# A change to a kernel

A Trainium2 kernel in raw Bass. Each change is traced through the code before it is run; then its result is given, and at the end why.

## The inputs

From the reference program:

~~~python
D_MODEL = 2048
BATCH = 1
SEQ = 256
DEPTH = 2
D_MIX = D_MODEL
GROUP_W = D_MIX // 4
EPS = 1e-6
ROPE_THETA = 10000.0
RET_HEADS = 4
RET_HD = GROUP_W // RET_HEADS
RET_CHUNK = 128
GLA_HEADS = 4
GLA_DK = GROUP_W // 2 // GLA_HEADS
GLA_DV = GROUP_W // GLA_HEADS
GLA_GATE_RANK = 16
GLA_TAU = 16.0
GLA_CHUNK = 64
POOL_GROUPS = 4
POOL_GW = GROUP_W // POOL_GROUPS
POOL_WINDOWS = (2, 4, 8, 16)
MLA_HEADS = 4
MLA_NOPE = 128
MLA_ROPE = 64
MLA_V = GROUP_W // MLA_HEADS
MLA_Q_RANK = D_MODEL // 4
MLA_KV_RANK = D_MODEL // 8
MLA_QBLOCK = 128
SPLIT_SIZES = (
    GROUP_W, GROUP_W, GROUP_W, GROUP_W,
    GLA_HEADS * GLA_DK, GLA_HEADS * GLA_DK, GROUP_W, GROUP_W,
    GLA_GATE_RANK, GLA_GATE_RANK,
    GROUP_W, GROUP_W,
    MLA_Q_RANK, MLA_KV_RANK, MLA_ROPE, GROUP_W,
)
IN_COLS = sum(SPLIT_SIZES)
kernel_name = "bidir_hybrid_headgroup_block"
_drawn_inputs = setup_inputs
def setup_inputs(seed: int = 0) -> dict:
    key = jax.random.key(seed)
    ks = jax.random.split(key, 20)
    f32 = jnp.float32
    def nrm(k, shape, scale):
        return jax.random.normal(k, shape, f32) * scale
    def gain(k, shape):
        return 1.0 + 0.02 * jax.random.normal(k, shape, f32)
    return {
        "x": jax.random.normal(ks[0], (BATCH, SEQ, D_MODEL), f32),
        "norm_g": gain(ks[1], (DEPTH, D_MODEL)),
        "w_in": nrm(ks[2], (DEPTH, D_MODEL, IN_COLS), D_MODEL ** -0.5),
        "ret_norm_g": gain(ks[3], (DEPTH, GROUP_W)),
        "gla_wa2_f": nrm(ks[4], (DEPTH, GLA_GATE_RANK, GLA_HEADS * GLA_DK), GLA_GATE_RANK ** -0.5),
        "gla_ba_f": nrm(ks[5], (DEPTH, GLA_HEADS * GLA_DK), 0.1),
        "gla_wa2_b": nrm(ks[6], (DEPTH, GLA_GATE_RANK, GLA_HEADS * GLA_DK), GLA_GATE_RANK ** -0.5),
        "gla_ba_b": nrm(ks[7], (DEPTH, GLA_HEADS * GLA_DK), 0.1),
        "gla_norm_g": gain(ks[8], (DEPTH, GROUP_W)),
        "pool_w": nrm(ks[9], (DEPTH, POOL_GROUPS, POOL_GW, POOL_GW), POOL_GW ** -0.5),
        "pool_scale": gain(ks[10], (DEPTH, GROUP_W)),
        "mla_q_norm_g": gain(ks[11], (DEPTH, MLA_Q_RANK)),
        "mla_wq_b": nrm(ks[12], (DEPTH, MLA_Q_RANK, MLA_HEADS * (MLA_NOPE + MLA_ROPE)), MLA_Q_RANK ** -0.5),
        "mla_kv_norm_g": gain(ks[13], (DEPTH, MLA_KV_RANK)),
        "mla_wkv_b": nrm(ks[14], (DEPTH, MLA_KV_RANK, MLA_HEADS * (MLA_NOPE + MLA_V)), MLA_KV_RANK ** -0.5),
        "mla_qk_norm_q": gain(ks[15], (DEPTH, MLA_NOPE + MLA_ROPE)),
        "mla_qk_norm_k": gain(ks[16], (DEPTH, MLA_NOPE + MLA_ROPE)),
        "w_out": nrm(ks[17], (DEPTH, D_MIX, D_MODEL), D_MIX ** -0.5),
    }
def setup_inputs(seed=0):
    import zlib
    import numpy as np
    out = dict(_drawn_inputs(seed))
    spreads = {}
    factors = {'ret_norm_g': 7.433,
     'gla_ba_f': 4.872,
     'gla_ba_b': 4.912,
     'gla_norm_g': 7.328,
     'pool_scale': 8.0,
     'mla_q_norm_g': 8.0,
     'mla_kv_norm_g': 8.0,
     'mla_qk_norm_q': 8.0,
     'mla_qk_norm_k': 8.0}
    for name, (base, spread) in spreads.items():
        noise = np.random.default_rng([zlib.crc32(name.encode()), seed]).standard_normal(out[name].shape)
        drawn = base * np.exp(spread * noise) if base else spread * noise
        out[name] = __import__('jax').numpy.asarray(drawn.astype(out[name].dtype))
    for name, factor in factors.items():
        out[name] = (out[name] * factor).astype(out[name].dtype)
    return out
~~~

## The kernel

This version passes the check below. Parts that the changes do not touch are left out, as marked.

~~~python
from contextlib import ExitStack
import concourse.bass as bass
from concourse import mybir
F32 = mybir.dt.float32
F32R = mybir.dt.float32r
I32 = mybir.dt.int32
U16 = mybir.dt.uint16
ALU = mybir.AluOpType
ACT = mybir.ActivationFunctionType
AX_X = mybir.AxisListType.X
P = 128
D_MODEL, SEQ, DEPTH = 2048, 256, 2
MT = SEQ // P
KT = D_MODEL // P
GROUP_W = D_MODEL // 4
HEADS = 4
# ... lines 17 to 31 left out
SLOT = {"D": 0, "B": GT, "A": 2 * GT, "C": 3 * GT}
STAGES = {}
for n_, w_ in (("mq", 512), ("lat", LAT_W), ("mg", 512), ("pv", 512), ("pg", 512), ("gqk", 512),
               ("gv", 512), ("gg", 512), ("rq", 512), ("rk", 512), ("rv", 512), ("rg", 512)):
    STAGES[n_] = (w_, "x", 0, KT, 2)
for i_ in range(2):
    STAGES[f"wq{i_}"] = (2 * QK_W, "y", SLOT["B"], Q_RANK // P, 2)
    STAGES[f"wkv{i_}"] = (512, "y", SLOT["A"], KV_RANK // P, 1)
for i_ in range(4):
    STAGES[f"out{i_}"] = (512, "y", 0, KT, 2)
ORDER = ([("mq", 8), ("lat", 8), ("mg", 8), ("pv", 2), ("wq0", 2), ("pv", 2), ("wq1", 2), ("pv", 2),
          ("wkv0", 2), ("pv", 1), ("wkv1", 2), ("pv", 1)]
         + [(n_, 8) for n_ in ("gqk", "gv", "gg", "rq", "rk", "rv", "rg", "pg")]
         + [("out0", 4), ("out1", 4), ("out0", 2), ("out1", 2), ("out0", 2), ("out1", 2), ("out2", 8), ("out3", 8)])
PAIR = {n_: i_ % 2 for i_, n_ in enumerate(
    ("mq", "lat", "mg", "pv", "gqk", "gv", "gg", "rq", "rk", "rv", "rg", "pg"))}
# ... lines 48 to 67 left out
               ("decay", HEADS * 3 * P), ("rcos", MT * HD // 2), ("rsin", MT * HD // 2),
               ("mcos", MT * ROPE // 2), ("msin", MT * ROPE // 2), ("mnsin", MT * ROPE // 2),
               ("edge", 2 * 4 * POOL_EDGE)):
    CONSTS[n_] = (nc_, w_)
    nc_ += w_
CONST_W = nc_
G_NORM, G_Y, G_QN, G_KVN, G_QK = 0, KT, 2 * KT, 2 * KT + 4, 2 * KT + 6
# ... lines 75 to 81 stand in the diff
class Signal:
    def __init__(self, sem, per_layer, primed, doubled=0, unit=1):
        self.sem, self.per_layer, self.primed, self.doubled, self.unit = sem, per_layer, primed, doubled, unit
    def at(self, l, n):
        extra = self.unit * self.doubled
        return self.sem, l * self.per_layer + (n + self.primed) + (extra if l else min(n, extra))
    def half(self, n):
        return self.sem, self.primed + (2 * n + 1) * self.unit
def build(nc, x_in, stream, mats_in, gains_in, consts_in, out):
    with ExitStack() as ctx:
# ... lines 92 to 118 left out
        turned16 = sb("turned16", [P, 2 * GT, SEQ], U16)
# ... lines 120 to 123 left out
        def area(at, width, pattern=None, **sizes):
            v = work[:, at:at + width]
            return v.rearrange(pattern, **sizes) if pattern else v
        x_sq = area(4096, KT * SEQ, "p (k t) -> p k t", k=KT)
        blank = area(0, P)
        zq = area(0, 1024, "p (m c) -> p m c", m=MT)
# ... lines 130 to 143 left out
        before = area(0, 4 * (SEQ + 2 * POOL_EDGE), "p (g t) -> p g t", g=4)
        window = area(5184, 1024, "p (g t) -> p g t", g=4)
        zb = area(7424, 1024, "p (m a c) -> p m a c", m=MT, a=2)
# ... lines 147 to 161 left out
        v_a = area(6144, 1024, "p (m c) -> p m c", m=MT)
        def halves(words):
            return words.bitcast(U16).rearrange("p (m a c) -> p m a c", m=MT, a=2)
        gate0_row, gate1_row = (g[:].rearrange("p m c -> p (m c)") for g in (gate0, gate1))
        parts_q, parts_h, parts_r, parts_y = (halves(w) for w in (area(4096, 1024), gate1_row, la_all[:],
                                                                  area(2112, 1024)))
        whole_q, whole_r = area(5120, 1024), sums_all[:, 0:1024]
# ... lines 169 to 175 stand in the diff
        chunk_parts = (parts_y, mixed16, mixed16, parts_y)
        delta = whole_d
        cols, cols_d = iter(range(64)), iter(range(1728, 1792))
        def stats(n):
            at = [next(cols) for _ in range(n)][0]
            return stat[:, at:at + n]
        def stats_d(n):
            at = [next(cols_d) for _ in range(n)][0]
            return work[:, at:at + n]
        x_ms, x_rs = stats(MT), stats(MT)
# ... lines 186 to 236 left out
        yD_ready = signal("yD_ready", 8)
        parted, turned = signal("parted", PARTED["out3"]), signal("turned", 32 * len(TURNS))
        whole_ready = signal("whole_ready", len(TURNS))
        yTD_rounded, yTD_ready = signal("yTD_rounded", 4), signal("yTD_ready", 4)
        u_ready, pooled_ready = signal("u_ready", MT), signal("pooled_ready", 4)
        cm_filled, mixed_ready, yC_ready = signal("cm_filled", 2, primed=1), signal("mixed_ready", 2), signal("yC_ready", 1)
        yTC_rounded, yTC_ready = signal("yTC_rounded", 4), signal("yTC_ready", 4)
        zb_ready, v_b_ready = signal("zb_ready", MT), signal("v_b_ready", MT)
# ... lines 245 to 284 left out
        def _(sp):
            def turn_by_dma(l, name, halves, m):
                steps = dict(TURNS)[name]
                sp.wait_ge(*parted.at(l, PARTED[name] - (steps - 1 - m if steps == 2 else 0)))
                if m == 0 and (l or name != "zq"):
                    sp.wait_ge(*whole_ready.at(l, TURN[name] - 1))
                if name in ("p0", "p1"):
                    sp.dma_start_transpose(turned_tile[:, m], halves[:, m]).then_inc(turned.sem, 16)
                else:
                    sp.dma_start_transpose(turned16[:, :, m * P:(m + 1) * P],
                                           halves[:, m].rearrange("p a c -> p (a c)")).then_inc(turned.sem, 16)
            for l in range(DEPTH):
                for j in range(GRANULES):
                    r = j % RING
                    if l == 0 and j < HALVED:
                        if j >= RING:
                            sp.wait_ge(*split[r].at(l, j // RING))
                        for i, sig in enumerate((x_loaded[j].sem, loaded[r].sem)):
                            sp.dma_start(xT[:, 2 * j + i, :], x_in[j // 2, :, 2 * (j % 2) + i]).then_inc(sig, 16)
# ... lines 304 to 312 stand in the diff
                        if j in (at, at + 1):
                            turn_by_dma(l, name, parts, j - at)
                    if l and j == 7:
                        for m in range(MT):
                            turn_by_dma(l - 1, "out3", chunk_parts[3], m)
                    sp.wait_ge(*split[r].at(l, j // RING))
                    sp.dma_start(raw[r][:], stream[l, j // RING, r]).then_inc(loaded[r].sem, 16)
# ... lines 320 to 328 left out
        def _(pe):
# ... lines 330 to 335 left out
            for l in range(DEPTH):
                pos = [0]
                def out_tile(j, t, slots, parts):
                    r = j % RING
                    into = bank[t]
                    for part in parts:
                        for i, slot in enumerate(slots):
                            at = slice(i * 512 + t * P, i * 512 + (t + 1) * P)
                            if part is lo:
# ... lines 345 to 353 left out
                    if lo in parts:
# ... lines 355 to 358 left out
                def last_chunk_granule(j, slots, first):
                    pe.wait_ge(*rounded[j % RING].at(l, j // RING + 1))
                    for t in range(4):
                        if first and t % 2 == 0:
                            pe.wait_ge(*parted.at(l, PARTED["out0"] + t))
# ... lines 364 to 367 left out
                def chunk_granule(j, c, slots):
# ... lines 369 to 372 left out
                    if slots[0] == 0:
                        pe.wait_ge(*(yA_ready.at(l, 8), mixed_ready.at(l, 2), taken[1].at(l, MT * PAIR_USES[1]),
                                     parted.at(l, PARTED["out0"]))[c])
# ... lines 376 to 391 left out
                def granules(upto):
                    for j in range(pos[0], upto):
# ... lines 394 to 408 left out
                        if first and name == "lat" and l:
                            pe.wait_ge(*parted.at(l - 1, PARTED["out2"]))
# ... lines 411 to 456 left out
                granules(12)
# ... lines 458 to 464 left out
                granules(20)
# ... lines 466 to 472 left out
                granules(25)
# ... lines 474 to 480 left out
                                              aT[rows].rearrange("p m t -> p (m t)"), start=True, stop=True)
                        if f:
                            mm.then_inc(la_filled.sem, 1)
                granules(47)
                pe.wait_ge(*q_turned.at(l, 1))
                turn(0, [qr[:, m, 2 * a:2 * a + 2, :].rearrange("p h c -> p (h c)") for a in range(2)
                         for m in range(MT)]).then_inc(tr_filled.sem, 1)
# ... lines 488 to 494 stand in the diff
                        if m == 0 and f == 0:
                            pe.wait_ge(*la_ready.at(l, 2))
                            pe.wait_ge(*qT_ready.at(l, 1))
                            pe.wait_ge(*kT_ready.at(l, 1))
                            pe.wait_ge(*qr_ready.at(l, 2))
                            pe.wait_ge(*kr_ready.at(l, 4))
                        for i, h in enumerate((2 * f, 2 * f + 1)):
                            acc = bank[b][:, i * SEQ:(i + 1) * SEQ]
                            q_hi = yT_hi[:, SLOT["B"] + h, m * P:(m + 1) * P]
                            q_lo = yT_lo[:, SLOT["B"] + h, m * P:(m + 1) * P]
                            k_hi, k_lo = yT_hi[:, SLOT["A"] + h, :], yT_lo[:, SLOT["A"] + h, :]
# ... lines 506 to 508 left out
                            nc.tensor.matmul(acc, yT_hi[:, SLOT["D"] + h, m * P:(m + 1) * P],
                                             yT_hi[:, SLOT["C"] + h, :], start=False, stop=False)
                            mm = nc.tensor.matmul(acc, yT_hi[:, SLOT["D"] + h, m * P:(m + 1) * P],
                                                  yT_lo[:, SLOT["C"] + h, :], start=False, stop=True)
                        mm.then_inc(sd_filled.sem, 1)
                scores_d(0)
                scores_d(1)
                def times_v(m):
                    for h in range(HEADS):
                        for j in range(MT):
                            mm = nc.tensor.matmul(bank[m][:, h * HD:(h + 1) * HD], probsT[m][:, h, j, :],
                                                  kv_sb[:, j, h, NOPE:NOPE + HD],
# ... lines 521 to 531 stand in the diff
                def scores_b(m):
                    for d in range(2):
                        for f in range(2):
                            for i in range(2):
                                rows = slice(64 * i, 64 * i + 64)
                                mm = nc.tensor.matmul(
                                    bank[(2 + 2 * m + i) % 4][:, (2 * d + f) * P:(2 * d + f + 1) * P],
# ... lines 539 to 543 left out
                pe.wait_ge(*yD_ready.at(l, 8))
                turn(0, [e_neg[:, d, f, d * P:(d + 1) * P] for d in range(2) for f in range(2)]
                     ).then_inc(kn_filled.sem, 1)
                granules(76)
# ... lines 548 to 558 left out
                granules(79)
# ... lines 560 to 571 left out
                granules(82)
# ... lines 573 to 581 left out
                granules(89)
# ... lines 583 to 588 left out
                granules(94)
                for h in range(HEADS):
# ... lines 591 to 596 left out
                    q_at, k_at = SLOT["A"] + h, SLOT["C"] + h
# ... lines 598 to 603 left out
                granules(98)
# ... lines 605 to 623 left out
                granules(GRANULES)
        @block.scalar
        def _(act):
# ... lines 627 to 629 left out
            for l in range(DEPTH):
                pos, step = [0], [0]
                gains = gains_all[:, l * GAIN_W:(l + 1) * GAIN_W]
                def splits(upto):
                    for j in range(pos[0], upto):
                        r = j % RING
                        act.wait_ge(*loaded[r].at(l, 16 * (j // RING + 1)))
                        act.wait_ge(*multiplied[r].at(l, j // RING))
                        per, width = len(PLAN[j][1]), STAGES[PLAN[j][0]][0]
                        cut = [t[r][:].rearrange("p (i n) -> p i n", i=2)[:, 0:per, 0:width] for t in (hi, raw)]
                        nc.scalar.activation(cut[0], cut[1], ACT.Copy).then_inc(rounded[r].sem, 1)
                    assert pos[0] <= upto
                    pos[0] = upto
# ... lines 643 to 648 left out
                def take(name, dst, rs, ready, func=ACT.Copy, cols=512):
                    stage_done(name)
                    a = PAIR[name]
                    for m in range(MT):
                        nc.scalar.activation(dst(m), pair[a][m][:, 0:cols], func,
                                             scale=rs[:, m:m + 1]).then_inc(ready.sem, 1)
                    act.wait_ge(*ready.at(l, take_n[name]))
                    for m in range(MT):
                        act.sem_inc(taken[a].sem, 1)
                take_n = {"mq": 2, "lat": 2, "mg": 2, "wq0": 2, "wq1": 4, "wkv0": 2, "wkv1": 4, "pv": 2,
                          "pg": 6, "gqk": 2, "gv": 2, "gg": 4, "rq": 2, "rk": 2, "rv": 2, "rg": 2}
                def round_tiles(f0, filled, rounded_, dst, b0, gain, n_banks=2, slot0=0):
                    for f in range(n_banks):
                        act.wait_ge(*filled.at(l, f0 + f + 1))
                        for i in range(2):
                            kt = 2 * f + i
                            nc.scalar.activation(dst[:, slot0 + kt, :], bank[(b0 + f) % 4][:, i * SEQ:(i + 1) * SEQ],
                                                 ACT.Copy, scale=gains[:, gain + kt:gain + kt + 1]
                                                 ).then_inc(rounded_.sem, 1)
                def round_whole(words, n, rounded_, slot, gain):
                    act.wait_ge(*whole_ready.at(l, TURN[n]))
                    for kt in range(GT):
                        nc.scalar.activation(yT_hi[:, slot + kt, :], words[:, kt * SEQ:(kt + 1) * SEQ], ACT.Copy,
                                             scale=gains[:, gain + kt:gain + kt + 1]
                                             ).then_inc(rounded_.sem, 1)
                def join(words, name):
                    act.wait_ge(*turned.at(l, 32 * TURN[name]))
                    nc.scalar.activation(words.bitcast(U16).rearrange("p (t a) -> p a t", a=2),
                                         turned16[:].rearrange("p (a k) t -> p a (k t)", a=2), ACT.Copy
                                         ).then_inc(whole_ready.sem, 1)
                def round_tile(kt):
                    nc.scalar.activation(xT_hi[:, kt, :], xT[:, kt, :], ACT.Copy,
# ... lines 681 to 685 left out
                def round_halves(j):
                    assert pos[0] == j
                    r = j % RING
                    for i in range(2):
# ... lines 690 to 697 left out
                        nc.scalar.activation(hi[r][:, half], raw[r][:, half], ACT.Copy).then_inc(rounded[r].sem, 1)
# ... lines 699 to 702 left out
                if l == 0:
                    act.wait_ge(cleared.sem, 1)
                    nc.scalar.activation(table_loader[:, 0:1], minus_half[:, 0:1], ACT.Copy)
# ... lines 706 to 720 left out
                take("mq", lambda m: zq[:, m, :], x_rs, zq_ready)
                splits(17)
                for m in range(MT):
                    nc.scalar.activation(gate0[:, m, :], zq[:, m, :], ACT.Square,
                                         accum_out=lq_sq[:, m:m + 1]).then_inc(lq_squared.sem, 1)
                splits(20)
                take("lat", lambda m: zlat[:, m, :], x_rs, zlat_ready, cols=LAT_W)
# ... lines 728 to 734 left out
                round_whole(whole_q, "zq", lqT_rounded, SLOT["B"], G_QN)
                splits(23)
                round_tiles(0, lk_filled, lkT_rounded, yT_hi, 2, G_KVN, n_banks=1, slot0=SLOT["A"])
                act.wait_ge(*aT_filled.at(l, 1))
                act.wait_ge(cleared.sem, 4)
                for d in range(2):
                    nc.scalar.activation(aT[64 * d + WA_ROW:64 * d + 64].rearrange("p m t -> p (m t)"),
                                         bank[3][WA_ROW:64, 0:SEQ], ACT.Copy).then_inc(aT_ready.sem, 1)
# ... lines 743 to 746 left out
                take("mg", lambda m: gate0[:, m, :], x_rs, gate0_ready, func=ACT.Silu)
# ... lines 748 to 756 left out
                take("wq0", lambda m: q_sb[:, m, 0:2, :].rearrange("p h c -> p (h c)"), lq_rs, q_ready, cols=2 * QK_W)
# ... lines 758 to 761 left out
                take("wq1", lambda m: q_sb[:, m, 2:4, :].rearrange("p h c -> p (h c)"), lq_rs, q_ready, cols=2 * QK_W)
# ... lines 763 to 768 left out
                act.wait_ge(*lk_rs_ready.at(l, 1))
                take("wkv0", lambda m: kv_sb[:, m, 0:2, :].rearrange("p h c -> p (h c)"), lk_rs, kv_ready)
                splits(41)
                take("wkv1", lambda m: kv_sb[:, m, 2:4, :].rearrange("p h c -> p (h c)"), lk_rs, kv_ready)
                for m in range(MT):
                    splits(41 + m)
                    act.wait_ge(*q_sq_read.at(l, 2))
# ... lines 776 to 783 stand in the diff
                                     whole_h.rearrange("p (h t) -> p h t", h=HEADS), ACT.Copy,
                                     scale=gains[:, G_QK:G_QK + 1]).then_inc(qT_rounded.sem, 1)
# ... lines 786 to 792 stand in the diff
                act.wait_ge(*tr_filled.at(l, 1))
                for i in range(2):
                    nc.scalar.activation(rotary(SLOT["D"], i, i), bank_rows(0, i), ACT.Copy).then_inc(qr_rounded.sem, 1)
                splits(50)
                act.wait_ge(*tr_filled.at(l, 2))
                for i in range(2):
                    for half in (i, 1 - i):
                        nc.scalar.activation(rotary(SLOT["C"], i, half), bank_rows(1, i), ACT.Copy
                                             ).then_inc(kr_rounded.sem, 1)
                splits(51)
                join(whole_k, "k")
                act.wait_ge(*whole_ready.at(l, TURN["k"]))
# ... lines 805 to 811 stand in the diff
                        act.wait_ge(*top_ready.at(l, n + 1))
                        for i in range(2):
                            h = 2 * f + i
                            at = m * HEADS + h
                            nc.scalar.activation(probs[:, m, h, :], bank[(2 + n) % 4][:, i * SEQ:(i + 1) * SEQ],
                                                 ACT.Exp, bias=neg_top[:, at:at + 1], scale=q_rs[:, at:at + 1],
                                                 accum_out=p_sum[:, at:at + 1]).then_inc(probs_ready.sem, 1)
                take("gqk", lambda m: zb[:, m].rearrange("p a c -> p (a c)"), x_rs, zb_ready)
                splits(58)
                act.wait_ge(*mid_ready.at(l, 1))
                nc.scalar.activation(e_mid[:].rearrange("p d f o -> p (d f o)"), sum_mid[:].rearrange("p d f o -> p (d f o)"),
                                     ACT.Exp, scale=1.0 / GLA_TAU).then_inc(e_mid_ready.sem, 1)
                def decays(d):
                    act.wait_ge(*rel_ready.at(l, d + 1))
# ... lines 826 to 840 stand in the diff
                take("rq", lambda m: gate1[:, m, :], x_rs, z_rq_ready)
                splits(75)
                act.wait_ge(*kn_filled.at(l, 1))
                nc.scalar.activation(k_dec[:].rearrange("p d c -> p (d c)"), bank[0][:], ACT.Copy
                                     ).then_inc(k_dec_ready.sem, 1)
                splits(78)
                act.wait_ge(*e_mid_ready.at(l, 1))
                act.wait_ge(*kv_filled.at(l, 1))
                for d in range(2):
                    for a in range(2):
                        nc.scalar.activation(state[:, d, a, :], bank[1][:, (2 * d + a) * HD:(2 * d + a + 1) * HD],
                                             ACT.Copy, scale=e_mid[:, d, a, 0:1]).then_inc(state_ready.sem, 1)
                splits(80)
                act.wait_ge(*k_b_ready.at(l, 2))
                join(whole_d, "D")
                round_whole(whole_d, "D", yTD_rounded, SLOT["D"], G_Y + SLOT["D"])
# ... lines 857 to 867 left out
                take("rk", lambda m: z_rk[:, m, :], x_rs, z_rk_ready)
                splits(90)
                take("rv", lambda m: v_a[:, m, :], x_rs, v_a_ready)
                splits(91)
                act.wait_ge(*whole_ready.at(l, TURN["rq"]))
                nc.scalar.activation(yT_hi[:, SLOT["A"]:SLOT["A"] + HEADS, :],
                                     whole_r.rearrange("p (h t) -> p h t", h=HEADS), ACT.Copy
                                     ).then_inc(qa_rounded.sem, 1)
                splits(92)
                for f in range(2):
                    act.wait_ge(*ak_filled.at(l, f + 1))
                    nc.scalar.activation(yT_hi[:, SLOT["C"] + 2 * f:SLOT["C"] + 2 * f + 2, :],
                                         bank[2 + f][:].rearrange("p (h t) -> p h t", h=2), ACT.Copy
                                         ).then_inc(ka_rounded.sem, 1)
                splits(97)
                join(whole_b, "B")
                round_whole(whole_b, "B", yTB_rounded, SLOT["B"], G_Y + SLOT["B"])
# ... lines 885 to 891 left out
                take("rg", lambda m: gate1[:, m, :], x_rs, gate1_ready, func=ACT.Silu)
                splits(101)
                for m in range(MT):
                    act.wait_ge(*cm_filled.at(l, m + 1))
                    nc.scalar.activation(mixed[:, m * 512:(m + 1) * 512], bank[2 + m][:], ACT.Copy
                                         ).then_inc(mixed_ready.sem, 1)
                splits(106)
                act.wait_ge(*parted.at(l, PARTED["B"]))
                take("pg", lambda m: gate0[:, m, :], x_rs, gate0_ready, func=ACT.Silu)
                splits(109)
                round_whole(whole_a, "A", yTA_rounded, SLOT["A"], G_Y + SLOT["A"])
                splits(114)
                round_whole(whole_c, "C", yTC_rounded, SLOT["C"], G_Y + SLOT["C"])
# ... lines 905 to 907 left out
        def _(dve):
# ... lines 909 to 913 left out
            for l in range(DEPTH):
# ... lines 915 to 923 left out
                def splits(upto):
                    for j in range(pos[0], upto):
                        split_granule(l, j)
                    assert pos[0] <= upto
                    pos[0] = upto
# ... lines 929 to 941 left out
                def part(words, ready, n, parts):
                    dve.wait_ge(*ready.at(l, n))
                    nc.vector.tensor_copy(parts, words.bitcast(U16).rearrange("p (m c a) -> p m a c", m=MT, a=2)
                                          ).then_inc(parted.sem, 1)
                def join(words, n):
                    dve.wait_ge(*turned.at(l, 32 * TURN[n]))
                    nc.vector.tensor_copy(words.bitcast(U16).rearrange("p (t a) -> p a t", a=2),
                                          turned16[:].rearrange("p (a k) t -> p a (k t)", a=2)
                                          ).then_inc(whole_ready.sem, 1)
# ... lines 951 to 981 left out
                def part_chunk(l, c):
                    j = END[f"out{c}"] - 1
                    dve.wait_ge(*multiplied[j % RING].at(l, j // RING + 1))
                    for m in range(MT):
                        nc.vector.tensor_copy(chunk_parts[c][:, m], chunk_banks(c)[m][:].bitcast(U16).rearrange(
                            "p (c a) -> p a c", a=2)).then_inc(parted.sem, 1)
                def fold_chunk(l, c):
                    dve.wait_ge(*turned.at(l, 32 * TURN[f"out{c}"]))
                    nc.vector.tensor_copy(delta.bitcast(U16).rearrange("p (t a) -> p a t", a=2),
                                          turned16[:].rearrange("p (a k) t -> p a (k t)", a=2)).then_inc(whole_ready.sem, 1)
                    dve.wait_ge(*whole_ready.at(l, TURN[f"out{c}"]))
# ... lines 993 to 1023 left out
                part(area(0, 1024), zq_ready, MT, parts_q)
# ... lines 1025 to 1028 left out
                join(whole_q, "zq")
# ... lines 1030 to 1033 left out
                lo_whole(whole_q, lqT_rounded, lqT_ready, SLOT["B"], G_QN)
                splits(23)
                lo_tiles(lkT_rounded, lkT_ready, yT_hi, yT_lo, 2, G_KVN, n_banks=1, slot0=SLOT["A"])
# ... lines 1037 to 1049 left out
                for m in range(MT):
                    splits(35 + m)
                    dve.wait_ge(*q_ready.at(l, 4))
                    nc.vector.tensor_copy(parts_h[:, m].rearrange("p a (h c) -> p a h c", h=HEADS),
                                          q_sb[:, m, :, 0:NOPE].bitcast(U16).rearrange("p h (c a) -> p a h c", a=2)
                                          ).then_inc(parted.sem, 1)
                for m in range(MT):
                    splits(38 + m)
                    dve.wait_ge(*q_squared.at(l, m + 1))
                    nc.vector.tensor_reduce(q_sq[:, m * HEADS:(m + 1) * HEADS],
                                            sq_q[m].rearrange("p (h c) -> p h c", h=HEADS), AX_X, ALU.add
# ... lines 1061 to 1069 stand in the diff
                    return bcast(rope_tab[:, which, part].rearrange("p m (o c) -> p m o c", o=1), 2, n)
                chained(nc.vector.tensor_tensor(qr[:], q_sb[:, :, :, NOPE:], table(0, 0, HEADS), ALU.mult))
                for a in range(2):
                    chained(nc.vector.tensor_tensor(
                        rot_d[:, :, :, a * half:(a + 1) * half],
                        q_sb[:, :, :, NOPE + (1 - a) * half:NOPE + (2 - a) * half],
                        table(0, 1, HEADS)[:, :, :, a * half:(a + 1) * half], ALU.mult))
# ... lines 1077 to 1090 left out
                at = slice(SLOT["B"], SLOT["B"] + HEADS)
# ... lines 1092 to 1101 left out
                chained(nc.vector.tensor_tensor(kpe[:], kpe[:], kpe_x[:], ALU.add))
                splits(45)
                dve.wait_ge(*k_rs_ready.at(l, 1))
                nc.vector.tensor_tensor(kv_sb[:, :, :, 0:NOPE], kv_sb[:, :, :, 0:NOPE], bcast(per_head(k_rs), 3, NOPE),
                                        ALU.mult).then_inc(k_scaled.sem, 1)
                nc.vector.tensor_tensor(kr[:], bcast(kpe[:].rearrange("p m (o c) -> p m o c", o=1), 2, HEADS),
                                        bcast(per_head(k_rs), 3, ROPE), ALU.mult).then_inc(k_turned.sem, 1)
# ... lines 1109 to 1116 stand in the diff
                        nc.vector.tensor_tensor_scan(sums[:, d, f, 1:SEQ + 1], gate, gate, 0.0, ALU.add, ALU.bypass
                                                     ).then_inc(summed.sem, 1)
                splits(49)
                dve.wait_ge(*qr_rounded.at(l, 2))
                for i in range(2):
                    nc.vector.tensor_tensor(rotary(SLOT["D"], i, 1 - i), bank_rows(0, i),
                                            rotary(SLOT["D"], i, i).bitcast(F32), ALU.subtract
# ... lines 1124 to 1126 left out
                for i in range(2):
                    for half in (i, 1 - i):
                        nc.vector.tensor_tensor(rotary(SLOT["C"], i, half, yT_lo), bank_rows(1, i),
                                                rotary(SLOT["C"], i, i).bitcast(F32), ALU.subtract
                                                ).then_inc(kr_ready.sem, 1)
                splits(52)
                dve.wait_ge(*kT_rounded.at(l, 1))
                at = slice(SLOT["A"], SLOT["A"] + HEADS)
                nc.vector.scalar_tensor_tensor(
# ... lines 1136 to 1143 stand in the diff
                        dve.wait_ge(*sd_filled.at(l, n + 1))
                        at = slice(2 * n, 2 * n + 2)
                        chained(nc.vector.tensor_reduce(top[:, at], bank[(2 + n) % 4][:].rearrange("p (h j) -> p h j", h=2),
                                                        AX_X, ALU.max))
                        nc.vector.scalar_tensor_tensor(out=neg_top[:, at], in0=top[:, at], scalar=-1.0, in1=q_rs[:, at],
                                                       op0=ALU.mult, op1=ALU.mult).then_inc(top_ready.sem, 1)
                def part_probs(m):
# ... lines 1151 to 1162 stand in the diff
                    nc.vector.tensor_tensor(la[:, d, :].rearrange("p (f m t) -> p f m t", f=2, m=MT),
                                            sums[:, d, :, 1 - d:1 - d + SEQ].rearrange("p f (m t) -> p f m t", m=MT),
                                            bcast(middles[:, d].rearrange("p f (m o) -> p f m o", o=1), 3, P),
# ... lines 1166 to 1174 stand in the diff
                        at = slice(h * HD, (h + 1) * HD)
                        tile = bank[2 + h % 2][:, (2 * b + h // 2) * HD:(2 * b + h // 2 + 1) * HD] if spread else bank[b][:, at]
# ... lines 1177 to 1192 stand in the diff
                    for i in range(2):
                        chained(nc.vector.tensor_tensor_scan(
# ... lines 1195 to 1212 stand in the diff
                    ends = window[:, :, at:at + POOL_EDGE]
                    chained(nc.vector.tensor_tensor(ends, ends, edge[:, e], ALU.mult))
                for g, w in enumerate(POOL_WINDOWS):
                    nc.vector.scalar_tensor_tensor(out=pooledT[:, g, :], in0=window[:, g, :], scalar=1.0 / w,
                                                   in1=whole_u[:, g * SEQ:(g + 1) * SEQ], op0=ALU.mult,
                                                   op1=ALU.subtract).then_inc(pooled_ready.sem, 1)
# ... lines 1219 to 1234 stand in the diff
                        if m:
                            dve.wait_ge(*score_b_ready.at(l, i + 1))
                        nc.vector.tensor_tensor(
                            picked[i].bitcast(I32),
                            bank[(2 + 2 * m + i) % 4][:].rearrange("p (d f t) -> p d f t", d=2, f=2).bitcast(I32),
                            bcast(keep_bits[:].rearrange("p d (o t) -> p d o t", o=1), 2, 2), ALU.bitwise_and
                            ).then_inc(picked_ready.sem, 1)
# ... lines 1242 to 1262 left out
                def turn_sum(rot, turned):
                    ra = rot[:].rearrange("p (m h) (a c) -> p (m h) a c", m=MT, a=2)
                    tb = rot_a[:].rearrange("p (m h) (a c) -> p (m h) a c", m=MT, a=2)
                    for a, op in enumerate((ALU.subtract, ALU.add)):
                        nc.vector.tensor_tensor(ra[:, :, a, :], ra[:, :, a, :], tb[:, :, a, :], op
                                                ).then_inc(turned.sem, 1)
                splits(76)
                dve.wait_ge(*z_rq_ready.at(l, MT))
                turn_cos(gate1, rq_rot)
                splits(77)
                turn_sin(gate1)
                splits(78)
                pick(0)
                splits(79)
                turn_sum(rq_rot, rq_turned)
                splits(80)
                part(area(0, 1024), rq_turned, 2, parts_r)
                splits(81)
                pick(1)
                splits(83)
                lo_whole(whole_d, yTD_rounded, yTD_ready, SLOT["D"], G_Y + SLOT["D"])
                splits(84)
                for m in range(MT):
                    head_squares(sq_b, m, ob_squared, o_sq_read)
                dve.wait_ge(*o_sq_read.at(l, 2))
                mean_square(o_sq, o_ms, HD, ob_ms_ready)
# ... lines 1289 to 1307 left out
                join(whole_r, "rq")
                splits(90)
                part(gate0_row, yB_ready, 8, parts_y)
                splits(91)
                dve.wait_ge(*qa_rounded.at(l, 1))
                at = slice(SLOT["A"], SLOT["A"] + HEADS)
# ... lines 1314 to 1316 left out
                lo_heads(ka_rounded, kT_a_ready, 2, SLOT["C"])
# ... lines 1318 to 1333 left out
                lo_whole(whole_b, yTB_rounded, yTB_ready, SLOT["B"], G_Y + SLOT["B"])
# ... lines 1335 to 1339 left out
                part(gate1_row, yA_ready, 8, parts_y)
# ... lines 1341 to 1343 left out
                nc.vector.tensor_tensor(gate0_row, mixed, gate0_row, ALU.mult).then_inc(yC_ready.sem, 1)
                splits(108)
                join(whole_a, "A")
                dve.wait_ge(*whole_ready.at(l, TURN["A"]))
                part(gate0_row, yC_ready, 1, parts_y)
                splits(110)
                lo_whole(whole_a, yTA_rounded, yTA_ready, SLOT["A"], G_Y + SLOT["A"])
                splits(113)
                join(whole_c, "C")
                splits(115)
                lo_whole(whole_c, yTC_rounded, yTC_ready, SLOT["C"], G_Y + SLOT["C"])
# ... lines 1355 to 1388 left out
        def _(pool):
# ... lines 1390 to 1396 left out
            for l in range(DEPTH):
# ... lines 1398 to 1402 left out
                rsqrt(x_ms, x_rs, x_ms_ready, x_rs_ready)
# ... lines 1404 to 1429 left out
        at, w = CONSTS[name]
# ... lines 1431 to 1460 left out
def lay_out(a):
    import numpy as np
    widths = (512, 512, 512, 512, 256, 256, 512, 512, 16, 16, 512, 512, 512, 256, 64, 512)
    names = ("rq", "rk", "rv", "rg", "gq", "gk", "gv", "gg", "af", "ab", "pv", "pg", "mq", "mkv", "mkr", "mg")
    at = dict(zip(names, np.cumsum((0,) + widths[:-1])))
    wide = dict(zip(names, widths))
    parts = {"lat": ("mkv", "af", "ab", "mkr"), "gqk": ("gq", "gk")}
    y_rows = [g * GROUP_W for g in (3, 1, 0, 2)]
    stream = np.zeros((DEPTH, GRANULES, P, 2, 512), np.float32)
    for l in range(DEPTH):
        for name, (width, src, base, n_slots, per) in STAGES.items():
# ... lines 1472 to 1478 left out
            else:
                w = np.concatenate([a["w_in"][l][:, at[n]:at[n] + wide[n]] for n in parts.get(name, (name,))], axis=1)
# ... lines 1481 to 1516 left out
~~~

## The check

Each version is built for the chip and then run in the instruction-level simulator with its race detector on. The run must end, and the outputs must be finite and agree with the reference within bounds. A version can fail by a data race, a semaphore race, a deadlock, NaN or inf, wrong values, a read of memory that it has not written, or a refusal by the build. The simulator fills memory that was never written with NaN and refuses most reads of bytes that still belong to an earlier tile.

## Change 1, to the kernel above

~~~diff
--- before.py
+++ after.py
@@ -75,7 +75,7 @@
 GAIN_W = 2 * KT + 8
 M_POOL, M_WA, M_ROPE = 0, GROUP_W, 2 * GROUP_W
 MAT_W = 2 * GROUP_W + 2 * ROPE
-TURNS = (("zq", 1), ("q", 2), ("u", 1), ("k", 2), ("p0", 1), ("p1", 1), ("zb", 1), ("D", 1), ("rq", 1), ("B", 1), ("A", 1), ("C", 1),
+TURNS = (("zq", 1), ("q", 2), ("k", 2), ("u", 1), ("p0", 1), ("p1", 1), ("zb", 1), ("D", 1), ("rq", 1), ("B", 1), ("A", 1), ("C", 1),
          ("out0", 2), ("out1", 2), ("out2", 2), ("out3", 2))
 TURN = {n_: i_ + 1 for i_, (n_, _) in enumerate(TURNS)}
 PARTED = {n_: sum(k_ for _, k_ in TURNS[:i_ + 1]) for i_, (n_, _) in enumerate(TURNS)}
@@ -169,7 +169,6 @@
         whole_u = q_heads[:].rearrange("p d f m t -> p (d f m t)")
         whole_h, whole_k, whole_z = whole_u, area(2304, 1024), sums_all[:, 0:1024]
         probs_parts = [w.bitcast(U16).rearrange("p (a c) -> p a c", a=2) for w in (gate1_row, area(6400, 1024))]
-        parts_k = halves(area(6400, 1024))
         whole_d, whole_b, whole_a, whole_c = sums_all[:, 0:1024], la_all[:], gate1_row, gate0_row
         mixed = area(4160, 1024)
         mixed16 = mixed.bitcast(U16).rearrange("p (m a c) -> p m a c", m=MT, a=2)
@@ -304,9 +303,9 @@
                             sp.dma_start(raw[r][:, i * 512:(i + 1) * 512],
                                          stream[l, j // RING, r, :, i * 512:(i + 1) * 512]).then_inc(sig, 16)
                         continue
-                    for name, at, parts in (("zq", 20, parts_q), ("q", 39, parts_h), ("u", 45, parts_h),
-                                            ("k", 48, parts_k), ("p0", 57, probs_parts[0]),
-                                            ("p1", 60, probs_parts[1]), ("zb", 66, parts_h), ("D", 70, parts_y), ("rq", 85, parts_r),
+                    for name, at, parts in (("zq", 20, parts_q), ("q", 41, parts_h), ("k", 51, parts_h),
+                                            ("u", 56, parts_h), ("p0", 61, probs_parts[0]),
+                                            ("p1", 65, probs_parts[1]), ("zb", 69, parts_h), ("D", 79, parts_r), ("rq", 85, parts_r),
                                             ("B", 94, parts_y), ("A", 108, parts_y), ("C", 113, parts_y),
                                             ("out0", 124, chunk_parts[0]), ("out1", 127, chunk_parts[1]),
                                             ("out2", 134, chunk_parts[2])):
@@ -488,7 +487,7 @@
                 pe.wait_ge(*k_turned.at(l, 1))
                 turn(1, [kr[:, m, 2 * a:2 * a + 2, :].rearrange("p h c -> p (h c)") for a in range(2)
                          for m in range(MT)]).then_inc(tr_filled.sem, 1)
-                granules(51)
+                granules(52)
                 def scores_d(m):
                     for f in range(2):
                         b = (2 + 2 * m + f) % 4
@@ -521,11 +520,11 @@
                                                   start=(h == 0 and j == 0), stop=(h == 3 and j == 1),
                                                   skip_group_check=True)
                     mm.then_inc(pv_done.sem, 1)
-                granules(59)
+                granules(60)
                 pe.wait_ge(*probs_ready.at(l, 8))
                 pe.wait_ge(*whole_ready.at(l, TURN["p0"]))
                 times_v(0)
-                granules(62)
+                granules(63)
                 pe.wait_ge(*whole_ready.at(l, TURN["p1"]))
                 times_v(1)
                 granules(73)
@@ -776,8 +775,6 @@
                     nc.scalar.activation(sq_k[m].rearrange("p (h c) -> p h c", h=HEADS),
                                          kv_sb[:, m, :, 0:NOPE], ACT.Square).then_inc(k_squared.sem, 1)
                 take("pv", lambda m: u[:, m, :], x_rs, u_ready)
-                nc.scalar.activation(parts_h, area(6400, 1024).bitcast(U16).rearrange("p (m c a) -> p m a c", m=MT, a=2),
-                                     ACT.Copy).then_inc(parted.sem, 1)
                 splits(43)
                 act.wait_ge(*whole_ready.at(l, TURN["q"]))
                 nc.scalar.activation(yT_hi[:, SLOT["B"]:SLOT["B"] + HEADS, :],
@@ -786,7 +783,7 @@
                 splits(46)
                 act.wait_ge(*k_scaled.at(l, 1))
                 for m in range(MT):
-                    nc.scalar.activation(parts_k[:, m].rearrange("p a (h c) -> p a h c", h=HEADS),
+                    nc.scalar.activation(parts_h[:, m].rearrange("p a (h c) -> p a h c", h=HEADS),
                                          kv_sb[:, m, :, 0:NOPE].bitcast(U16).rearrange("p h (c a) -> p a h c", a=2),
                                          ACT.Copy).then_inc(parted.sem, 1)
                 splits(49)
@@ -805,7 +802,7 @@
                 nc.scalar.activation(yT_hi[:, SLOT["A"]:SLOT["A"] + HEADS, :],
                                      whole_k.rearrange("p (h t) -> p h t", h=HEADS), ACT.Copy,
                                      scale=gains[:, G_QK + 1:G_QK + 2]).then_inc(kT_rounded.sem, 1)
-                splits(55)
+                splits(56)
                 for m in range(MT):
                     for f in range(2):
                         n = 2 * m + f
@@ -826,15 +823,15 @@
                     for dst, sign in ((e_pos, 1.0 - 2.0 * d), (e_neg, 2.0 * d - 1.0)):
                         nc.scalar.activation(dst[:, d].rearrange("p f t -> p (f t)"), la[:, d, :], ACT.Exp,
                                              scale=sign / GLA_TAU).then_inc(e_ready.sem, 1)
-                splits(63)
+                splits(65)
                 act.wait_ge(*turned.at(l, 32 * TURN["p1"]))
                 take("gv", lambda m: v_b[:, m, :], x_rs, v_b_ready)
-                splits(64)
+                splits(66)
                 act.wait_ge(*pv_done.at(l, 2))
                 decays(0)
-                splits(65)
+                splits(67)
                 decays(1)
-                splits(67)
+                splits(74)
                 act.wait_ge(*parted.at(l, PARTED["D"]))
                 take("gg", lambda m: gate0[:, m, :], x_rs, gate0_ready, func=ACT.Silu)
                 splits(74)
@@ -1061,9 +1058,8 @@
                                             ).then_inc(q_sq_read.sem, 1)
                 dve.wait_ge(*q_sq_read.at(l, 2))
                 nc.vector.tensor_scalar(q_ms, q_sq, QK_W * EPS, None, ALU.add).then_inc(q_ms_ready.sem, 1)
-                splits(40)
+                splits(41)
                 join(whole_h, "q")
-                splits(41)
                 dve.wait_ge(*tabs_ready.at(l, 6))
                 half = ROPE // 2
                 def table(which, part, n):
@@ -1109,8 +1105,6 @@
                 chained(nc.vector.memset(sums[:, :, :, 0:1], 0.0))
                 for d in range(2):
                     splits(46 + d)
-                    if d:
-                        join(whole_u, "u")
                     dve.wait_ge(*la_ready.at(l, d + 1))
                     for f in range(2):
                         gate = la[:, d, f * SEQ:(f + 1) * SEQ]
@@ -1136,8 +1130,9 @@
                     out=yT_lo[:, at, :], in0=whole_k.rearrange("p (h t) -> p h t", h=HEADS),
                     scalar=gains[:, G_QK + 1:G_QK + 2], in1=yT_hi[:, at, :].bitcast(F32),
                     op0=ALU.mult, op1=ALU.subtract).then_inc(kT_ready.sem, 1)
+                part(area(6400, 1024), u_ready, MT, parts_h)
                 dve.wait_ge(*q_rs_ready.at(l, 1))
-                splits(54)
+                splits(55)
                 for m in range(MT):
                     for f in range(2):
                         n = 2 * m + f
@@ -1151,12 +1146,13 @@
                     dve.wait_ge(*probs_ready.at(l, 4 * m + 4))
                     nc.vector.tensor_copy(probs_parts[m], probs[:, m].rearrange("p h j -> p (h j)").bitcast(U16)
                                           .rearrange("p (c a) -> p a c", a=2)).then_inc(parted.sem, 1)
-                splits(56)
+                join(whole_u, "u")
+                splits(57)
                 part_probs(0)
-                splits(57)
+                splits(58)
                 part_probs(1)
                 chained(nc.vector.reciprocal(p_inv, p_sum))
-                splits(58)
+                splits(59)
                 middles = sums[:, :, :, GLA_MID:GLA_MID + P + 1:P]
                 for d in range(2):
                     dve.wait_ge(*summed.at(l, 2 * d + 2))
@@ -1166,9 +1162,9 @@
                                             ALU.subtract).then_inc(rel_ready.sem, 1)
                 nc.vector.tensor_tensor(sum_mid[:], middles[:, :, :, 1:2], middles[:, :, :, 0:1], ALU.subtract
                                         ).then_inc(mid_ready.sem, 1)
-                splits(59)
+                splits(61)
                 join(probsT[0].rearrange("p h j t -> p (h j t)"), "p0")
-                splits(60)
+                splits(62)
                 part(area(7424, 1024), zb_ready, MT, parts_h)
                 def gated(b, y, m, scales, ready, spread=False):
                     for h in range(HEADS):
@@ -1177,16 +1173,15 @@
                         nc.vector.scalar_tensor_tensor(
                             out=y[:, m, at], in0=tile, scalar=scales[:, m * HEADS + h:m * HEADS + h + 1],
                             in1=y[:, m, at], op0=ALU.mult, op1=ALU.mult).then_inc(ready.sem, 1)
-                splits(61)
+                splits(64)
                 dve.wait_ge(*gate0_ready.at(l, MT))
                 dve.wait_ge(*pv_done.at(l, 1))
                 gated(0, gate0, 0, p_inv, yD_ready)
-                splits(62)
+                splits(65)
                 join(probsT[1].rearrange("p h j t -> p (h j t)"), "p1")
-                splits(64)
+                splits(67)
                 dve.wait_ge(*pv_done.at(l, 2))
                 gated(1, gate0, 1, p_inv, yD_ready)
-                part(gate0_row, yD_ready, 8, parts_y)
                 chained(nc.vector.memset(before[:, :, 0:POOL_EDGE + 1], 0.0))
                 def running_sums(f):
                     dve.wait_ge(*whole_ready.at(l, TURN["u"]))
@@ -1195,18 +1190,16 @@
                             before[:, 2 * f + i, POOL_EDGE + 1:POOL_EDGE + 1 + SEQ],
                             whole_u[:, (2 * f + i) * SEQ:(2 * f + i + 1) * SEQ], whole_u[:, 0:SEQ], 0.0,
                             ALU.add, ALU.bypass))
-                splits(65)
                 running_sums(0)
-                splits(66)
+                splits(68)
                 running_sums(1)
-                splits(67)
                 chained(nc.vector.tensor_copy(before[:, :, POOL_EDGE + 1 + SEQ:],
                                               bcast(before[:, :, POOL_EDGE + SEQ:POOL_EDGE + SEQ + 1], 2, POOL_EDGE - 1)))
                 for g, w in enumerate(POOL_WINDOWS):
                     late, early = POOL_EDGE + w // 2, POOL_EDGE - w // 2
                     chained(nc.vector.tensor_tensor(window[:, g, :], before[:, g, late:late + SEQ],
                                                     before[:, g, early:early + SEQ], ALU.subtract))
-                splits(68)
+                splits(69)
                 join(whole_z, "zb")
                 edge = const("edge").rearrange("p (e g t) -> p e g t", e=2, g=4)
                 for e, at in enumerate((0, SEQ - POOL_EDGE)):
@@ -1219,16 +1212,18 @@
                 dve.wait_ge(*e_ready.at(l, 4))
                 dve.wait_ge(*pooled_ready.at(l, 4))
                 for d in range(2):
-                    splits(69 + d)
+                    splits(70 + d)
                     nc.vector.scalar_tensor_tensor(
                         out=q_heads[:, d].rearrange("p f m t -> p (f m t)"), in0=whole_z[:, 0:512], scalar=GLA_DK ** -0.5,
                         in1=e_pos[:, d].rearrange("p f t -> p (f t)"), op0=ALU.mult, op1=ALU.mult
                         ).then_inc(q_b_ready.sem, 1)
-                splits(71)
+                splits(72)
                 for d in range(2):
                     nc.vector.tensor_tensor(e_neg[:, d].rearrange("p f t -> p (f t)"), whole_z[:, 512:1024],
                                             e_neg[:, d].rearrange("p f t -> p (f t)"), ALU.mult
                                             ).then_inc(k_b_ready.sem, 1)
+                splits(73)
+                part(gate0_row, yD_ready, 8, parts_r)
                 def pick(m):
                     for i in range(2):
                         dve.wait_ge(*sb_filled.at(l, 2 * m + i + 1))
~~~

### Trace

1. The hunks, in order.
- `TURNS`: "k" now precedes "u". TURN becomes zq 1, q 2, k 3, u 4, p0 5, p1 6, zb 7, D 8, rq 9. PARTED becomes zq 1, q 3, k 5, u 6, p0 7, p1 8, zb 9, D 10, rq 11.
- `parts_k` (work 6400..7423) goes.
- SP table: q 41, k 51 from `parts_h`, u 56, p0 61, p1 65, zb 69, D 79 from `parts_r` (was `parts_y`).
- PE: `granules` bounds 51→52, 59→60, 62→63.
- ACT: the split of u goes; k is split into `parts_h`; `splits` bounds move; "gg" is taken after `splits(74)`.
- DVE: joins of q and u move, the split of u is added after `kT_ready`, bounds 55 to 73 move, and D is split after `splits(73)` into `parts_r`.

2. Does `parted` still count in the order of TURNS? DVE adds zq (1) and q (2). ACT adds k (2) after `k_scaled`. DVE adds u after its wait on `kT_rounded`, which ACT increments after `join(whole_k, "k")`, so k's two come first. Then p0, p1, zb and D all come from DVE. SP waits 2 and 3 for q, 4 and 5 for k, 6 for u. The counts match.

3. Does `whole_ready` stay in order? Turn k waits 2 (q joined), u waits 3 (ACT's join of k), p0 waits 4 (DVE's join of u). Each join waits `turned` at 32 times its TURN, and SP issues a turn only after the previous join. `turned16` is thus read before it is overwritten.

4. `parts_h` is gate1. Is k written there while q's transposes still read it? ACT has passed `act.wait_ge(*whole_ready.at(l, TURN["q"]))`, and that join waits `turned` 64. Safe. The split of u there follows `kT_rounded`, hence `turned` 96. `part_probs(0)` writes the same gate1 words after `join(whole_u, "u")`, `turned` 128. zb's split follows the join of p0. All close. Other users of gate1 around granules 47 to 55 would stand in left-out lines.

5. u at 6400 now lives until DVE's `part(area(6400, 1024), u_ready, MT, parts_h)`. The next printed writer is `part_probs(1)`, later on the same engine, after the join of u. `whole_u` overwrites `whole_h` after q has been consumed: the join comes after DVE has seen the scores, for which PE waited `qT_ready`. Closed.

6. Can the early turns deadlock? RING is left out; the pair `granules(52)` and `splits(56)` suits 4, because ACT's granule 55 waits for granule 51 multiplied. Taking 4: k turns at 51 and 52, and load 51 needs split 47. DVE passes `splits(49)` without k's join. u turns at 56 and 57; load 56 needs split 52, and DVE has reached `splits(55)`. PE reaches granule 51 before `scores_d`, which frees ACT's granule 55. No cycle.

7. The next group: join p0 at 61 (turns 61, 62; load 61 needs split 57) closes. PE does granules up to 59, then waits for p0. DVE's granule 60 needs about multiplied 56. Join p1 at 65: turns 65 and 66, load 65 needs split 61, ACT's granule 64 needs multiplied 60, and PE does up to 62 before it waits for p1. ACT's `splits(67)` reaches granule 66, needing multiplied 62, which is exactly the last one done. Closed.

8. "gg" ends at granule 63 in pair 0, and "rk" starts there at 72. PE's granule 72 waits for gg to be taken. ACT takes it after granule 73, which needs multiplied 69, and after D's split, which DVE does after granule 72. Both are reachable without PE's granule 72. The take's overwrite of gate0 is held by `parted` at 10. No hang.

9. D's split writes `parts_r`, which is `la_all[:]`. Does ACT still read `la` in `decays`? DVE has passed `dve.wait_ge(*e_ready.at(l, 4))`, after all four Exp activations. Safe against that reader.

10. Who writes `la_all` next? DVE's printed sequence is `splits(79)`, `turn_sum(rq_rot, rq_turned)`, `splits(80)`, `part(area(0, 1024), rq_turned, 2, parts_r)`. That `part` waits only for `rq_turned`, which DVE itself increments in `turn_sum`, and then copies over all of `parts_r`. Before the change D lay in `parts_y`, at work 2112, so these two did not meet.

11. Is there an indirect order after D's transposes? SP issues `turn_by_dma(l, "D", parts_r, 0)` at j = 79 and m = 1 at j = 80. The `turned` count of 32 * 8 = 256 shows that both have read their source. Its printed waiter is ACT's `join(whole_d, "D")`, after ACT's `splits(80)`. DVE's `splits(80)` ends with granule 79, whose `rounded` ACT gives before that join. Load 79 is issued before SP comes to j = 80, so granule 79 can be split before the second transpose is even issued.

12. Could load 79 at least cover m = 0? It is issued after that transpose on the same queue. The Trainium skill's DMA page says that completion is not FIFO per issuing engine, and that the completion semaphore is the ordering available. Whatever load 79 shows of m = 0, m = 1 has not even that issue order in its favour.

13. Could another wait on DVE supply it? `turn_cos` waits `z_rq_ready`, given by ACT's take of "rq" before the join of D. `pick(0)` waits `sb_filled` from PE, whose scores use q and k of the GLA. `pick(1)` and `lo_whole(whole_d, yTD_rounded, ...)` come after the overwriting copy. The body of `split_granule` is left out; by the printed order, granule 79 must be obtainable from ACT before ACT joins D. No printed path runs from `turned` 256 to the copy.

14. Does SP's own wait for "rq" help? At j = 85 it waits `parted` at 11 and `whole_ready` at 8. This orders the rq transpose and the reuse of `turned16`. It does not hold back DVE's earlier write of `parts_r`. The suspicion stands: DVE writes `la_all` while the D transposes may be reading it or have yet to read it. If the copy wins, D's columns would carry rq's halves.

15. The remaining places: `whole_d` overwrites `whole_z` in sums_all after ACT's `k_b_ready` at 2, which closes. zb turns at 69 and 70 with its split after 62 and its join after `splits(69)`; load 69 needs split 65. No refused operand appears: the new `part` calls are U16 copies in SBUF, the same form as their neighbours.

16. Forecast: the one fault found is the unordered write of `parts_r` by the "rq" split against the reads of the "D" transposes. It is missing from the ordering on every schedule, in layer 0 already, and a race detector would report it before wrong values are compared. The counts and deadlock chains close.

Verdict before the run: it fails with a data race (chance of passing: 5 in 100).

### Result

The version deadlocked.

~~~text
DeadlockException: Deadlock detected!
simulate(): machine quiescent with 54 timeline(s) still parked — deadlock:
  core 0 I-1727: parked on SemWait { wait: SyncWait { sync_type: semaphore, id: 106, ant_name: Some("rounded2"), wait_mode: sem_ge_imm, wait_value: Some(17), wait_reg: None }, receive_overhead_ns: 29 }
  core 0 I-1746: parked on Device
~~~

## Trying a fix

The excerpt names one wait, `rounded2` at 17, and not its engine. Ring 4 and two doubled counts per slot (likely; those lines are left out) give n = 15, granule 58. ACT's `splits(58)` stops at granule 57, then ACT waits `mid_ready`. The change raised DVE's bound to `splits(59)`, so DVE needs granule 58 rounded before it gives `mid_ready`. Each waits for the other. ACT must round granule 58 first; raising its bound keeps the new DVE order, and granule 58 needs only granule 54 multiplied, which follows the scores. No other printed bound crosses this way. Steps 9 to 14 found a separate fault: "rq" overwrites `parts_r` unordered with D's transposes. DVE must wait `turned` for D before that copy.

~~~diff
--- before.py
+++ after.py
@@ -815,5 +815,5 @@
                                                  accum_out=p_sum[:, at:at + 1]).then_inc(probs_ready.sem, 1)
                 take("gqk", lambda m: zb[:, m].rearrange("p a c -> p (a c)"), x_rs, zb_ready)
-                splits(58)
+                splits(59)
                 act.wait_ge(*mid_ready.at(l, 1))
                 nc.scalar.activation(e_mid[:].rearrange("p d f o -> p (d f o)"), sum_mid[:].rearrange("p d f o -> p (d f o)"),
@@ -1272,4 +1272,5 @@
                 turn_sum(rq_rot, rq_turned)
                 splits(80)
+                dve.wait_ge(*turned.at(l, 32 * TURN["D"]))
                 part(area(0, 1024), rq_turned, 2, parts_r)
                 splits(81)
~~~

ACT now rounds granule 58 before `mid_ready`; load 58 needs split 54, which DVE finished before the scores. The new DVE wait for `turned` at 256 needs SP to pass load 79, hence split 75, and DVE's earlier split of D, so it adds no cycle, and D's reads end before the copy. The turns of "rq" follow `parted` 11, so the count is unambiguous. The remaining risk is an overlap with buffers whose lines are left out. Chance of passing: 80 in 100.

The patched version passed the check.

The check passed, so the cycle over granule 58 is gone; the second hunk, run only with the first, is not proven. The patch was not run on a chip. It cures and keeps the change, but ACT rounds granule 58 before e_mid's Exp, and the "rq" copy waits for D's transposes. "ACT must round granule 58 first" is too strong: DVE's `splits(58)` would also do. "needs only granule 54 multiplied" omits load 58. The ring and doubled counts were guessed, and the body of `split_granule` is left out, so that the parked wait is DVE's wait for granule 58 is inferred.

## Why change 1 failed

The rule comes from the code: each engine's block executes its waits in order. Before the change DVE's bound before `middles` equalled ACT's, and D's halves lay in `parts_y`, apart from those of "rq". A chip would be harmed too, since the Trainium skill's page on debugging hangs lists an unsatisfiable set of semaphore waits as a cause.

The trace in hindsight. Step 7 went wrong. It says "PE does granules up to 59, then waits for p0", assuming that ACT had rounded 58 and 59, and tested only ring distances and the SP turns. No step compared the bounds on the two sides of `mid_ready`, though both are printed. Step 16's "deadlock chains close" is therefore false.

Step 16 also ranked badly: the race it names begins around granule 79, after the stop at 58. No run showed that race by itself. The printed order in steps 10 to 14 supports it, and the patched version orders the "rq" split after `turned` for D.

To carry over. When a change moves the granule bounds of one engine in a ring shared by several, compare at every cross-engine wait how many granules the waiting engine has supplied (here rounded) with how many the signalling engine must consume (here split) before it signals. Include the bounds that the diff leaves unchanged.
